# A change to a kernel

A Trainium2 kernel in raw Bass. Each change is traced through the code before it is run; then its result is given, and at the end why.

## The inputs

From the reference program:

~~~python
D_MODEL = 2048
BATCH = 1
SEQ = 512
DEPTH = 1
CHUNK = 64
Q_BLOCK = 128
ROPE_THETA = 10000.0
EPS = 1e-6
MIX_WIDTH = D_MODEL
HEAD_DIM = 128
A_WIDTH = MIX_WIDTH // 2
B_WIDTH = MIX_WIDTH - A_WIDTH
A_HEADS = A_WIDTH // HEAD_DIM
B_HEADS = B_WIDTH // HEAD_DIM
IDX_HEADS = 16
IDX_DIM = 64
TOPK_MAX = 256
SPLITS = (A_WIDTH, A_WIDTH, A_WIDTH, A_WIDTH, IDX_HEADS * IDX_DIM, IDX_DIM, IDX_HEADS,
          B_WIDTH, B_WIDTH, B_WIDTH, B_WIDTH)
N_IN = sum(SPLITS)
DEPTH_2 = 2
SB_HEADS = 8
SB_HEAD_DIM = 128
SB_WIDTH = SB_HEADS * SB_HEAD_DIM
POOL_WINDOWS = (2, 4, 8, 16)
POOL_GROUPS = len(POOL_WINDOWS)
POOL_WIDTH = D_MODEL - SB_WIDTH
POOL_GROUP_DIM = POOL_WIDTH // POOL_GROUPS
MIX_WIDTH_2 = SB_WIDTH + POOL_WIDTH
EVEN_IN = 4 * SB_WIDTH + 2 * POOL_WIDTH
BLOCK_Q = 128
RWKV_HEAD_DIM = 64
RWKV_HEADS = D_MODEL // RWKV_HEAD_DIM
DECAY_LORA = 96
ICLR_LORA = 96
GN_EPS = 64e-5
L2_EPS = 1e-12
LN_EPS = 1e-5
DEEPNORM_ALPHA = (2 * DEPTH_2) ** 0.25
def setup_inputs(seed=0):
    out = dict(first_inputs(seed))
    for name, value in second_inputs(seed + 1).items():
        if name != "x":
            out[name + "_2"] = value
    return out
def setup_inputs(seed=0):
    import zlib
    import numpy as np
    out = dict(_drawn_inputs(seed))
    spreads = {}
    factors = {'ada_b': 4.129,
     'norm_g': 8.0,
     'q_norm_g': 8.0,
     'k_norm_g': 8.0,
     'idx_k_norm_g': 8.0,
     'hgrn_lb_logits': 8.0,
     'hgrn_norm_g': 8.0,
     'ev_pool_scale_2': 4.14,
     'od_w1_2': 8.0,
     'od_w2_2': 8.0,
     'od_a0_2': 8.0,
     'od_k_k_2': 36.091,
     'od_k_a_2': 6.318,
     'od_gn_w_2': 6.85,
     'od_gn_b_2': 25.707}
    for name, (base, spread) in spreads.items():
        noise = np.random.default_rng([zlib.crc32(name.encode()), seed]).standard_normal(out[name].shape)
        drawn = base * np.exp(spread * noise) if base else spread * noise
        out[name] = jnp.asarray(drawn.astype(out[name].dtype))
    for name, factor in factors.items():
        out[name] = (out[name] * factor).astype(out[name].dtype)
    return out
~~~

## The kernel

This version passes the check below. Parts that the changes do not touch are left out, as marked.

~~~python
import math
from contextlib import ExitStack
import numpy as np
import concourse.bass as bass
from concourse import mybir
F32 = mybir.dt.float32
F32R = mybir.dt.float32r
I32 = mybir.dt.int32
ACT = mybir.ActivationFunctionType
ALU = mybir.AluOpType
AX = mybir.AxisListType
P = 128
SEQ = 512
D = 2048
KT = D // P
TB = SEQ // P
SLOTS = 4
SKT = KT // SLOTS
GC = 512
HEADS = 8
HD = 128
IDX_HEADS, IDX_DIM, N_SEL = 16, 64, 128
CH = 64
NCH = SEQ // CH
PAIRS = KT
# ... lines 26 to 29 left out
IDX_SCALE = IDX_DIM ** -0.5
# ... lines 31 to 37 left out
G_HG = G_ATT + HEADS
G_OUT1 = G_HG + HEADS
G_EVA = G_OUT1 + 4
G_POOL = G_EVA + HEADS
G_OUT2 = G_POOL + 4
G_LORA = G_OUT2 + 4
G_RW = G_LORA + 2
G_OUT3 = G_RW + 16
GROUPS = G_OUT3 + 4
COLS = {}
# ... lines 48 to 51 left out
    COLS[_name] = _at
    _at += _n
NCOLS = _at
# ... lines 55 to 68 left out
CAUSAL = sum(ROW_W)
def wait(eng, sem, value):
    if not isinstance(value, int) or value > 0:
        eng.wait_ge(sem, value)
def tile(buf, i):
    return buf[:, bass.ds(i * SEQ, SEQ)]
def build(nc, xT, positions, cols_d, mats_d, causal_i_d, rows_d, band_d, wpool_d, lora_d, ada_d, w_d, out):
    ctx = ExitStack()
    with ctx:
        def sb(name, shape, dt=F32):
            return ctx.enter_context(nc.sbuf_tensor(name, shape, dt))
        def sem(name):
# ... lines 81 to 92 left out
        X = sb("X", [P, KT * SEQ])
        RAW = [sb(f"RAW{r}", [P, SKT * GC]) for r in range(2)]
        NWK = 18
        WK = sb("WK", [P, NWK * SEQ])
        TBL = sb("TBL", [P, CAUSAL + 4 * SEQ])
        COL = sb("COL", [P, NCOLS])
        MOD = sb("MOD", [P, 48])
        LB = sb("LB", [P, 8])
        OMLB = sb("OMLB", [P, 8])
        MAT = sb("MAT", [P, NMATS * P])
# ... lines 103 to 108 stand in the diff
            i = MATS.index(name)
            return MAT[:, i * P:(i + 1) * P]
        def col(name, i=0):
            return COL[:, bass.ds(COLS[name] + i, 1)]
        def wk(i, n=1):
            return WK[:, i * SEQ:(i + n) * SEQ]
# ... lines 115 to 137 left out
        raw_in = [sem(f"raw_in{r}") for r in range(2)]
        wh_ready = sem("wh_ready")
        wl_ready = sem("wl_ready")
        slot_done = sem("slot_done")
        evac_a = sem("evac_a")
        evac_d = sem("evac_d")
        src_ready = sem("src_ready")
        xh_ready = sem("xh_ready")
        xl_ready = sem("xl_ready")
        table_in = sem("table_in")
        band_in = sem("band_in")
        S = {}
        def s(name):
            if name not in S:
                S[name] = sem(name)
            return S[name]
# ... lines 154 to 189 left out
        def ada_dve(dve, cg, b):
            wait(dve, row_sum, cg - 1)
            for k in range(SLOTS):
# ... lines 193 to 198 left out
                else:
                    nc.vector.scalar_tensor_tensor(ada_sum(b), w, c, ada_sum(b), ALU.mult,
                                                   ALU.add).then_inc(ada_added, 1)
        def pe_slot(pe, G, k, refill=None, tiles=4, bank=None):
            bank = PJ if bank is None else bank
            g = SLOTS * G + k
            if refill is not None:
                wait(pe, xl_ready, KT * refill + SKT * (k + 1))
            wait(pe, wl_ready, g + 1)
            for n in range(tiles):
                for j in range(SKT):
# ... lines 210 to 213 left out
                    first, last = k == 0 and j == 0, k == SLOTS - 1 and j == SKT - 1
# ... lines 215 to 217 left out
            m.then_inc(slot_done, 1)
        def pe_group(pe, G, steps=None, refill=None, tiles=4, bank=None, ago=0):
            wait(pe, evac_a, G - ago)
            wait(pe, evac_d, G - ago)
            for k in range(SLOTS):
                pe_slot(pe, G, k, refill, tiles, bank)
                if steps is not None:
                    steps(k)
            if steps is not None:
                steps(4)
        def act_split(act, G, k):
            g = SLOTS * G + k
            wait(act, raw_in[k % 2], 16 * (2 * G + k // 2 + 1))
            wait(act, slot_done, g - 1)
            nc.scalar.activation(WH[k % 2][:, :, :], RAW[k % 2][:, :].rearrange("p (j n) -> p j n", j=SKT),
                                 ACT.Copy).then_inc(wh_ready, 1)
        def dve_split(dve, G, k):
            g = SLOTS * G + k
            wait(dve, wh_ready, g + 1)
            nc.vector.tensor_tensor(WL[k % 2][:, :, :], RAW[k % 2][:, :].rearrange("p (j n) -> p j n", j=SKT),
# ... lines 238 to 246 stand in the diff
            wait(act, slot_done, SLOTS * (G + 1))
            evac()
# ... lines 249 to 261 stand in the diff
            wait(dve, slot_done, SLOTS * (G + 1))
            evac()
# ... lines 264 to 269 stand in the diff
            for kt in tiles:
                wait(act, src_ready, KT * e + kt + 1)
                if kt % SKT == 0:
                    wait(act, slot_done, SLOTS * (G - 1) + kt // SKT + 1)
                nc.scalar.activation(tile(XH, kt), src(kt), ACT.Copy).then_inc(xh_ready, 1)
        def dve_refill(dve, e, src, tiles=range(KT)):
            for kt in tiles:
                wait(dve, xh_ready, KT * e + kt + 1)
                nc.vector.tensor_tensor(tile(XL, kt), src(kt), tile(XH, kt).bitcast(F32),
                                        ALU.subtract).then_inc(xl_ready, 1)
        def evac_act_plain(n0, n1, scale0=1.0):
            def f():
                if scale0 != 1.0:
                    nc.scalar.activation(wk(0), PJ[:, 0, :], ACT.Copy, scale=scale0)
                    nc.scalar.activation(wk(1), PJ[:, 1, :], ACT.Copy).then_inc(evac_a, 1)
                else:
                    nc.scalar.activation(WK[:, n0 * SEQ:n1 * SEQ].rearrange("p (b n) -> p b n", n=SEQ),
                                         PJ[:, n0:n1, :], ACT.Copy).then_inc(evac_a, 1)
            return f
        def evac_dve_plain(n0, n1):
            def f():
                nc.vector.tensor_copy(WK[:, n0 * SEQ:n1 * SEQ].rearrange("p (b n) -> p b n", n=SEQ),
                                      PJ[:, n0:n1, :]).then_inc(evac_d, 1)
# ... lines 293 to 330 left out
        def att_act(act, h, k):
            if k == 0:
                wait(act, s("at_stat"), h + 1)
                nc.scalar.activation(wk(6, 2).rearrange("p (b n) -> p b n", n=SEQ), AB[:, 0:2, :], ACT.Sqrt,
                                     bias=SC[:, 0:1]).then_inc(s("at_sd"), 1)
# ... lines 336 to 452 left out
        def qi_act(act, u, k):
            if k == 1:
                for n in range(32):
# ... lines 456 to 458 left out
                    nc.scalar.activation(wk(13 + n % 2)[:, 0:ROW_W[b]], AB[:, n % 4, 0:ROW_W[b]], ACT.Relu,
                                         scale=IDX_SCALE).then_inc(ix("relu"), 1)
# ... lines 461 to 561 left out
        def hg_pe(pe, h, k):
            if k == 1:
                wait(pe, hg("scaled"), h + 1)
                wait(pe, s("mix_done"), HEADS + h)
                transpose_blocks(AB[:, 0, :], wk(2))
                transpose_blocks(AB[:, 1, :], wk(10))
                for bank, z in ((2, 9), (3, 14)):
                    for t in range(TB):
                        ts = slice(t * P, (t + 1) * P)
                        m = nc.tensor.matmul(AB[:, bank, ts], wk(z)[:, ts], wk(z)[:, ts], start=True, stop=True)
                m.then_inc(hg("tok"), 1)
            elif k == 2:
                wait(pe, hg("v"), h + 1)
                wait(pe, hg("kl"), h + 1)
                for t in range(TB):
                    ts = slice(t * P, (t + 1) * P)
                    nc.tensor.matmul(AB[:, 2, ts], wk(12)[:, ts], wk(11)[:, ts], start=True, stop=True)
                for t in range(TB):
                    m = nc.tensor.matmul(AB[:, t // 2, (t % 2) * 2 * P:(t % 2 + 1) * 2 * P],
                                         wk(8)[:, t * P:(t + 1) * P], VP(t), start=True, stop=True)
                m.then_inc(hg("prod"), 1)
            elif k == 3:
                wait(pe, hg("state"), h + 1)
                for t in range(TB):
                    ts = slice(t * P, (t + 1) * P)
                    nc.tensor.matmul(AB[:, 3, ts], wk(17)[:, ts], wk(9)[:, ts], start=True, stop=True)
                    for c in (2 * t, 2 * t + 1):
                        if c:
                            cs = slice(c * CH, (c + 1) * CH)
                            m = nc.tensor.matmul(AB[:, 3, cs], ST(c), wk(13)[:, cs], start=False,
                                                 stop=True, skip_group_check=True)
                m.then_inc(hg("o"), 1)
            elif k == 4:
                wait(pe, hg("sq"), h + 1)
                nc.tensor.matmul(AB[:, 0, :], mat("mean128"), wk(11), start=True, stop=True).then_inc(hg("ms"), 1)
        def hg_act(act, h, k):
            if k == 0:
                hg_act_decays(act, h)
            elif k == 1:
                wait(act, hg("tok"), h + 1)
                nc.scalar.activation(wk(8), AB[:, 1, :], ACT.Copy).then_inc(hg("kl"), 1)
            elif k == 3:
                wait(act, hg("o"), h + 1)
                nc.scalar.activation(wk(10), AB[:, 3, :], ACT.Copy)
                nc.scalar.activation(wk(11), AB[:, 3, :], ACT.Square).then_inc(hg("sq"), 1)
            elif k == 4:
                wait(act, hg("ms"), h + 1)
                nc.scalar.activation(wk(12), AB[:, 0, :], ACT.Sqrt, bias=SC[:, 0:1]).then_inc(hg("sd"), 1)
        def hg_dve(dve, h, k):
# ... lines 611 to 650 left out
        def out_act(act, g, n, gate, bank):
            def f():
                wait(act, s("res_added"), g)
                for j in (2, 3):
                    scale = MOD[:, bass.ds(32 + n + j, 1)] if gate else 1.0
# ... lines 656 to 694 left out
        def ln_act(act, l):
# ... lines 696 to 701 left out
            for kt in range(KT):
                wait(act, s("ln_scaled"), KT * l + kt + 1)
                nc.scalar.activation(tile(X, kt), tile(X, kt), ACT.Identity, scale=col("ln_g", KT * l + kt),
                                     bias=col("ln_b", KT * l + kt)).then_inc(s("ln_out"), 1)
# ... lines 706 to 715 left out
                nc.vector.tensor_tensor(tile(X, kt), tile(X, kt), RSTD, ALU.mult).then_inc(s("ln_scaled"), 1)
# ... lines 717 to 725 left out
        def sb_pe(pe, h, k):
# ... lines 727 to 735 left out
            elif k == 2:
                wait(pe, sk("sp"), h + 1)
                for kb in range(TB):
                    more = kb < TB - 1
# ... lines 740 to 771 left out
        def sb_dve(dve, h, k):
# ... lines 773 to 775 left out
            elif k == 1:
                z, a, sp = (WK[:, i * SEQ:i * SEQ + CAUSAL] for i in (4, 7, 10))
# ... lines 778 to 814 left out
        def pool_pe(pe, g, k):
# ... lines 816 to 832 left out
            elif k == 2:
# ... lines 834 to 839 left out
                m.then_inc(pk("mixed"), 1)
# ... lines 841 to 848 left out
        def pool_dve(dve, g, k):
# ... lines 850 to 852 left out
            elif k == 2:
                wait(dve, pk("mixed"), g + 1)
                wait(dve, pk("gs"), g + 1)
                for d in range(2):
# ... lines 857 to 873 stand in the diff
        def rw_act(act, n, bank):
            def f():
                wait(act, s("rk_stored"), 16 * n)
                nc.scalar.activation(blocks4(wk(0, 2)), bank[:, 0:2, :], ACT.Copy).then_inc(evac_a, 1)
            return f
        def rw_dve(dve, n, bank):
            def f():
                wait(dve, s("rk_stored"), 16 * n)
                nc.vector.tensor_copy(blocks4(wk(2, 2)), bank[:, 2:4, :]).then_inc(evac_d, 1)
            return f
        def ws(i, n=1):
            buf, first = ((WS, 0) if i < 48 else (RAW[0], 48) if i < 52 else (RAW[1], 52) if i < 56 else
                          (TBL, 54) if i < 58 else (WK, 42))
            return buf[:, (i - first) * SEQ:(i - first + n) * SEQ]
# ... lines 888 to 891 left out
        bank = lambda i: PJ[:, i, :] if i < 4 else AB[:, i - 4, :]
# ... lines 893 to 899 left out
        own = lambda a, f: a[rows(f), :].rearrange("p (c n) -> p c n", n=CH)
        diag = lambda a, f: a[rows(f)].rearrange("p (c n) -> p c n", n=P)[:, :, f * CH:(f + 1) * CH]
        (T_R, T_KEY, T_V, T_G, T_LOGW, T_A, T_B, T_BP, T_EB, T_EBP, T_EN, T_KK, T_NORM, T_K2, T_BONUS, T_RR,
         T_AKK, T_SG, T_WX, T_GS) = range(20)
        T_K, T_D, T_E, T_VT = 20, 22, 24, 26
# ... lines 905 to 911 left out
        LEVELS = 5
        L2_SHIFT = 20
# ... lines 914 to 920 stand in the diff
        def wv_pool(pool, p):
            pool.wait_ge(wv("nt_sb"), p + 1)
            for i in range(LEVELS):
                if i == 1:
                    pool.wait_ge(wv("xy"), 11 * p + 2)
                if i >= 2:
                    pool.wait_ge(wv("wm"), 10 * p + 2 * i - 2)
                nc.gpsimd.tensor_tensor(by_mat(ws(T_L[i % 2], 2)), by_mat(ws(T_N, 2)), mats8(f"lev{i + 2}t"),
                                        ALU.mult).then_inc(wv("lmask"), 1)
        def wv_load(sp, p):
            for m in range(4):
                sp.dma_start(ws(m), rkvg_d[m, bass.ds(p, 1), :, :].rearrange("a p n -> (a p) n")
                               ).then_inc(wv("in"), 16)
            sp.dma_start(LW2.rearrange("p (j n) -> p j n", j=2),
                           lora_d.rearrange("p (j n) -> p j n", j=2)[:, :, bass.ds(p * P, P)]
                           ).then_inc(wv("in"), 16)
# ... lines 937 to 946 left out
        def act_inputs(act, q, part):
# ... lines 948 to 955 left out
            elif part == 3:
                act.wait_ge(wv("ssm"), q + 1)
                nc.scalar.activation(ws(T_NORM), ws(T_NORM), ACT.Ln, scale=2.0 ** L2_SHIFT)
# ... lines 959 to 964 stand in the diff
                nc.scalar.activation(ws(T_EB), ws(T_B), ACT.Exp)
                nc.scalar.activation(DECN, ws(T_B)[:, CH - 1:SEQ:CH], ACT.Exp).then_inc(wv("exps"), 1)
        def dve_inputs(dve, q, part):
            V, STT, TS = nc.vector.tensor_tensor, nc.vector.scalar_tensor_tensor, nc.vector.tensor_scalar
            if part == 0:
                dve.wait_ge(wv("in"), 80 * q + 80)
                TS(ws(T_KK), ws(T_KEY), col("k_k", q), None, ALU.mult).then_inc(wv("kk"), 1)
            elif part == 2:
                dve.wait_ge(wv("sig"), q + 1)
                TS(ws(T_LOGW), ws(T_LOGW), -math.exp(-0.5), None, ALU.mult)
                TS(ws(T_K2), ws(T_A), 1.0, col("k_a", q), ALU.subtract, ALU.mult)
                dve.drain()
                nc.vector.tensor_tensor_scan(ws(T_B), RSET, ws(T_LOGW), 0.0, ALU.mult, ALU.add)
                STT(ws(T_K2), ws(T_K2), 1.0, ws(T_KEY), ALU.add, ALU.mult)
                dve.drain()
                V(ws(T_BP), ws(T_B), ws(T_LOGW), ALU.subtract).then_inc(wv("sums"), 1)
                dve.wait_ge(wv("ss"), q + 1)
                TS(ws(T_NORM), bank(6), L2_EPS ** 2, None, ALU.max).then_inc(wv("ssm"), 1)
            elif part == 3:
                STT(ws(T_BONUS), ws(T_R), col("r_k", q), ws(T_K2), ALU.mult, ALU.mult)
                dve.wait_ge(wv("rnorm"), q + 1)
# ... lines 986 to 998 stand in the diff
        def products(b, lhs, rhs, done, width=P):
# ... lines 1000 to 1002 left out
            m.then_inc(done, 1)
# ... lines 1004 to 1036 left out
        def dve_first_blocks(dve, q):
            V = nc.vector.tensor_tensor
# ... lines 1039 to 1048 left out
            V(by_mat(ws(T_Y, 2)), mats8("ident"), by_mat(ws(T_Y, 2)), ALU.subtract).then_inc(wv("xy"), 2)
        def dve_masks(dve, q):
            V = nc.vector.tensor_tensor
# ... lines 1052 to 1057 left out
            dve.drain().then_inc(wv("bt_sb"), 1)
        def dve_last_inputs(dve, q):
            V = nc.vector.tensor_tensor
# ... lines 1061 to 1064 left out
            dve.drain().then_inc(wv("free"), 1)
        def wv_pe(pe, p, more):
            for i in range(LEVELS):
                lvl = T_L[i % 2]
                pe.wait_ge(wv("lmask"), LEVELS * p + i + 1)
                for f in range(2):
                    pe.wait_ge(wv("xy"), 11 * p + 2 + (2 * (i - 1) + f + 1 if i else 0))
# ... lines 1072 to 1074 left out
                    m.then_inc(wv("wm"), 1)
                if i == 0:
                    pe.wait_ge(wv("bt_sb"), p + 1)
# ... lines 1078 to 1083 stand in the diff
                    pe.wait_ge(wv("w_sb"), 10 * p + 2 * i + f + 1)
                    for c in range(4 * f, 4 * f + 4):
                        if i < LEVELS - 1:
                            nc.tensor.matmul(bank(2 + f)[:, (c % 4) * CH:(c % 4 + 1) * CH], wc(T_Y, c), wx(T_WX, c),
                                             start=True, stop=True)
                        m = nc.tensor.matmul(bc(4, c), wc(T_W, c), wc(T_Y, c), start=True, stop=True)
# ... lines 1090 to 1096 stand in the diff
            products(2, lambda c: wc(T_P, c), lambda c: wx(T_RD, c), wv("fg"), CH)
            pe.wait_ge(wv("q_sb"), p + 1)
# ... lines 1099 to 1120 left out
            if more:
                pe_matrices(pe, p + 1, 6)
            pe.wait_ge(wv("osq"), p + 1)
# ... lines 1124 to 1130 stand in the diff
            for i in range(LEVELS):
                for f in range(2):
                    act.wait_ge(wv("wm"), 10 * p + 2 * i + f + 1)
# ... lines 1134 to 1138 left out
                    m.then_inc(wv("w_sb"), 1)
                if i == 0:
                    act.wait_ge(wv("r1m"), p + 1)
                    nc.scalar.activation(two(ws(T_R1, 2)), banks(6), ACT.Copy).then_inc(wv("r1"), 1)
                if more:
                    act_inputs(act, p + 1, i)
            act.wait_ge(wv("pq"), 2 * p + 1)
            nc.scalar.activation(two(ws(T_P, 2)), banks(2), ACT.Copy).then_inc(wv("p_sb"), 1)
# ... lines 1147 to 1155 left out
            nc.scalar.activation(ws(T_O2), ws(T_O2), ACT.Exp, scale=-0.5).then_inc(wv("ors"), 1)
        def wv_dve(dve, p, more):
            V, STT = nc.vector.tensor_tensor, nc.vector.scalar_tensor_tensor
            for i in range(LEVELS):
                for f in range(2):
                    dve.wait_ge(wv("ym"), 10 * p + 2 * i + f + 1)
                    if i < LEVELS - 1:
                        V(xh_(T_X, f), xh_(T_X, f), bank(2 + f)[:, 0:SEQ // 2], ALU.subtract)
                    m = V(wh(T_Y, f), wh(T_Y, f), bank(4 + f), ALU.subtract)
                    if i < LEVELS - 1 or f:
# ... lines 1166 to 1176 stand in the diff
            V(ws(T_REFF), ws(T_RR), bank(2), ALU.subtract)
            dve.wait_ge(wv("fg"), 3 * p + 3)
            V(by_mat(ws(T_GG, 2)), bm(6), DEC.unsqueeze(2).to_broadcast([P, NCH, P]), ALU.mult)
            dve.drain().then_inc(wv("fgr"), 1)
            for c in range(1, NCH - 1):
                dve.wait_ge(wv("hop"), 6 * p + c)
                STT(wc(T_S, c + 1), bank(c % 2)[:, 0:P], DEC[:, c:c + 1], wc(T_GG, c), ALU.mult,
                    ALU.add).then_inc(wv("st"), 1)
# ... lines 1185 to 1189 left out
            V(ws(T_O), ws(T_O), bank(2), ALU.subtract).then_inc(wv("oc"), 1)
            if more:
                dve_masks(dve, p + 1)
            dve.wait_ge(wv("ors"), p + 1)
# ... lines 1194 to 1197 left out
            V(tile(WK, p), ws(T_O), ws(T_GS), ALU.mult).then_inc(wv("done"), 1)
# ... lines 1199 to 1205 left out
        def _(sp):
            sp.dma_start(COL[:, :], cols_d).then_inc(cols_in, 16)
            for k in range(SLOTS):
                sp.dma_start(WK[:, k * 4 * SEQ:(k + 1) * 4 * SEQ], ada_d[0, k]).then_inc(ada_in[k], 16)
            sp.dma_start(MAT[:, :], mats_d).then_inc(consts_in, 16)
            sp.dma_start(CI[:, :], causal_i_d).then_inc(consts_in, 16)
            sp.dma_start(MASK.bitcast(I32)[:, 0:SEQ], positions).then_inc(consts_in, 16)
            for q in range(4):
                sp.dma_start(X[:, q * 4 * SEQ:(q + 1) * 4 * SEQ].rearrange("p (k n) -> p k n", n=SEQ),
                             xT.rearrange("(k p) n -> p k n", p=P)[:, q * 4:(q + 1) * 4, :]).then_inc(x_in, 16)
            with sp.Fori(1, ADA_GROUPS) as cg:
                for k in range(SLOTS):
                    sp.wait_ge(ada_used, SLOTS * (cg - 1) + (k + 1))
                    sp.wait_ge(ada_added, SLOTS * (cg - 1) + (k + 1))
# ... lines 1220 to 1222 left out
            for k in range(SLOTS):
                wait(sp, wl_ready, k - 1)
                sp.dma_start(RAW[k % 2][:, :], w_d[0, k]).then_inc(raw_in[k % 2], 16)
            def w_load(G):
                for k in range(SLOTS):
                    sp.wait_ge(wl_ready, SLOTS * G + (k - 1))
                    sp.dma_start(RAW[k % 2][:, :], w_d[bass.ds(G, 1), k, :, :].rearrange("a p n -> (a p) n")
                                 ).then_inc(raw_in[k % 2], 16)
            with sp.Fori(1, G_OUT3) as G:
                w_load(G)
            sp.wait_ge(s("rk_stored"), 256)
            sp.wait_ge(wl_ready, SLOTS * G_OUT3)
            sp.wait_ge(slot_done, SLOTS * G_OUT3)
            wv_load(sp, 0)
            with sp.Fori(0, PAIRS - 1) as p:
                sp.wait_ge(wv("free"), p + 1)
                wv_load(sp, p + 1)
            sp.wait_ge(wv("done"), PAIRS)
            with sp.Fori(G_OUT3, GROUPS) as G:
                w_load(G)
            for kt in range(KT):
                sp.wait_ge(s("ln_out"), KT + kt + 1)
                sp.dma_start(out[kt], tile(X, kt)).then_inc(s("out_stored"), 16)
            sp.wait_ge(s("out_stored"), 16 * KT)
        @block.gpsimd
        def _(pool):
            pool.wait_ge(ix("roped"), 2)
            pool.dma_start(RESET, rows_d[:, 0:SEQ]).then_inc(table_in, 16)
            pool.wait_ge(s("mix_done"), HEADS)
            pool.dma_start(BAND, band_d).then_inc(band_in, 16)
            pool.wait_ge(s("mix_done"), 2 * HEADS)
            for g in range(4):
                wait(pool, s("res_added"), g)
                src = xT.rearrange("(k p) n -> p k n", p=P)
                pool.dma_start(blocks4(wk(0, 4)), src[:, 4 * g:4 * g + 4, :]).then_inc(s("res_in"), 16)
                pool.wait_ge(s("res_added"), g + 1)
                pool.dma_start(x1_d[4 * g:4 * g + 4].rearrange("k p n -> p k n"),
                               blocks4(X[:, 4 * g * SEQ:4 * (g + 1) * SEQ])).then_inc(s("res_stored"), 16)
            for g in range(4):
                pool.wait_ge(s("mix_done"), PBASE if g == 0 else PBASE + g)
                pool.dma_start(WP, wpool_d[g]).then_inc(pk("w_in"), 16)
            pool.wait_ge(s("mix_done"), PBASE + 4)
            pool.wait_ge(s("res_stored"), 64)
            for g in range(4):
                wait(pool, s("res_added"), 4 + g)
                pool.dma_start(blocks4(wk(0, 4)), x1_d[4 * g:4 * g + 4].rearrange("k p n -> p k n")
                               ).then_inc(s("res_in"), 16)
            for n in range(16):
                m, g = n // 4, n % 4
                pool.wait_ge(evac_a, G_RW + n + 1)
                pool.wait_ge(evac_d, G_RW + n + 1)
                pool.dma_start(rkvg_d[m, 4 * g:4 * g + 4].rearrange("k p n -> p k n"),
                               blocks4(wk(0, 4))).then_inc(s("rk_stored"), 16)
            pool.wait_ge(s("rk_stored"), 256)
            pool.wait_ge(wl_ready, SLOTS * G_OUT3)
            pool.wait_ge(slot_done, SLOTS * G_OUT3)
            pool.dma_start(RSET, rows_d[:, 0:SEQ]).then_inc(s("reset_in"), 16)
            nc.gpsimd.memset(ws(T_K, 8), 0.0).then_inc(wv("zero"), 1)
            nc.gpsimd.memset(ws(T_W, 2), 0.0).then_inc(wv("zero"), 1)
# ... lines 1282 to 1284 left out
        def _(pe):
# ... lines 1286 to 1297 left out
            with pe.Fori(1, HEADS) as h:
                pe_group(pe, G_ATT + h, steps=lambda k: att_pe(pe, h - 1, k))
# ... lines 1300 to 1314 stand in the diff
            pe_group(pe, G_POOL, steps=lambda k: sb_pe(pe, HEADS - 1, k))
            with pe.Fori(1, 4) as g:
                pe_group(pe, G_POOL + g, steps=lambda k: pool_pe(pe, g - 1, k))
            for k in range(5):
                pool_pe(pe, 3, k)
            pe_out(G_OUT2, 3)
            ln_pe(pe, 0)
            pe_group(pe, G_LORA, refill=4, tiles=1)
            pe_group(pe, G_LORA + 1, refill=5, tiles=1, bank=AB, ago=1)
            with pe.Fori(0, 4) as m:
                for g in range(4):
                    pe_group(pe, G_RW + 4 * m + g, refill=6 + m if g == 0 else None, bank=(PJ, AB)[g % 2], ago=1)
            pe.wait_ge(evac_a, G_OUT3)
            pe.wait_ge(evac_d, G_OUT3)
            for i in range(LEVELS):
                pe_inputs(pe, 0, i)
            for i in range(8):
                pe_matrices(pe, 0, i)
            with pe.Fori(0, PAIRS - 1) as p:
                wv_pe(pe, p, True)
            wv_pe(pe, PAIRS - 1, False)
            pe_out(G_OUT3, 10)
            ln_pe(pe, 1)
        @block.scalar
        def _(act):
            act.wait_ge(cols_in, 16)
            nc.scalar.activation(SILU, COL[:, COLS["c"]:COLS["c"] + KT], ACT.Silu).then_inc(silu_c, 1)
            for kt in range(KT):
# ... lines 1343 to 1345 left out
                nc.scalar.activation(wk(16 + kt % 2), tile(X, kt), ACT.Square).then_inc(x_sq, 1)
# ... lines 1347 to 1353 left out
            nc.scalar.activation(wk(16), AB[:, 0, :], ACT.Sqrt, bias=SC[:, 0:1]).then_inc(x_sd, 1)
            nc.scalar.activation(SMALL[:, 64:80], COL[:, COLS["lb0"]:COLS["lb0"] + 16], ACT.Exp)
            nc.scalar.drain().then_inc(mod_done, 1)
            with act.Fori(2, ADA_GROUPS // 2) as i:
# ... lines 1358 to 1364 stand in the diff
            act_group(act, G_QI + 1, evac_act_plain(0, 2), steps=lambda k: qi_act(act, 0, k))
# ... lines 1366 to 1370 left out
            act_group(act, G_HG, evac_act_plain(0, 2), steps=lambda k: att_act(act, HEADS - 1, k),
                      pre=lambda: hg_act_pre(act, 0, G_HG))
# ... lines 1373 to 1385 stand in the diff
            with act.Fori(1, HEADS) as h:
                act_group(act, G_EVA + h, evac_act_plain(0, 2, ATT_SCALE), steps=lambda k: sb_act(act, h - 1, k),
                          pre=lambda: sb_act_pre(act, h, G_EVA + h))
# ... lines 1389 to 1394 left out
                pool_act(act, 3, k)
# ... lines 1396 to 1401 stand in the diff
                      steps=lambda k: k < SLOTS and mix_act(act, 5, k, G_LORA + 1))
            act_group(act, G_LORA + 1, lambda: nc.scalar.drain().then_inc(evac_a, 1),
# ... lines 1404 to 1414 left out
            act_matrices(act, 0)
            with act.Fori(0, PAIRS - 1) as p:
# ... lines 1417 to 1423 stand in the diff
                    act_group(act, G_OUT3 + 2 * i + j, out_act(act, 8 + 2 * i + j, 8 * i + 4 * j, False, b))
            for j, b in enumerate((PJ, AB)):
# ... lines 1426 to 1428 left out
        def _(dve):
            nc.vector.memset(SC[:, 0:1], RMS_EPS)
            nc.vector.memset(SC[:, 1:2], LN_EPS)
# ... lines 1432 to 1438 stand in the diff
            dve.drain()
# ... lines 1440 to 1481 left out
            nc.vector.scalar_tensor_tensor(MOD[:, 16:32], MOD[:, 16:32], 1.0,
                                           COL[:, COLS["norm_g"]:COLS["norm_g"] + 16], ALU.add, ALU.mult)
            dve.drain()
# ... lines 1485 to 1491 stand in the diff
            dve_group(dve, G_QI + 1, evac_dve_plain(2, 4), steps=lambda k: qi_dve(dve, 0, k))
# ... lines 1493 to 1495 left out
            dve_group(dve, G_HG, evac_dve_plain(2, 4), steps=lambda k: att_dve(dve, HEADS - 1, k),
                      pre=lambda: hg_dve_pre(dve, 0))
# ... lines 1498 to 1512 stand in the diff
            dve_group(dve, G_EVA, evac_dve_plain(2, 4))
            with dve.Fori(1, HEADS) as h:
                dve_group(dve, G_EVA + h, evac_dve_plain(2, 4), steps=lambda k: sb_dve(dve, h - 1, k))
# ... lines 1516 to 1520 left out
            dve.drain().then_inc(src_ready, KT)
            dve_refill(dve, 3, lambda kt: tile(X, kt))
            nc.vector.memset(SUM, 0.0)
            dve.drain()
            dve_out(G_OUT2, 4, 2)
            ln_dve(dve, 0)
            dve.wait_ge(s("ln_out"), KT)
            for k in range(SLOTS):
                mix_dve(dve, 4, k)
            dve_group(dve, G_LORA, lambda: dve.drain().then_inc(evac_d, 1),
                      steps=lambda k: k < SLOTS and mix_dve(dve, 5, k))
            dve_group(dve, G_LORA + 1, lambda: nc.vector.tensor_copy(TA, AB[:, 0, :]).then_inc(evac_d, 1),
                      steps=lambda k: k < SLOTS and mix_dve(dve, 6, k))
            with dve.Fori(0, 3) as m:
                for g in range(4):
                    dve_group(dve, G_RW + 4 * m + g, rw_dve(dve, 4 * m + g, (PJ, AB)[g % 2]),
                              steps=(lambda k: k < SLOTS and mix_dve(dve, 7 + m, k)) if g == 3 else None)
            for g in range(4):
# ... lines 1539 to 1545 stand in the diff
            dve_masks(dve, 0)
            dve_last_inputs(dve, 0)
            with dve.Fori(0, PAIRS - 1) as p:
                wv_dve(dve, p, True)
# ... lines 1550 to 1556 stand in the diff
                    G = G_OUT3 + 2 * i + j
                    dve_group(dve, G, out_dve(dve, 8 + 2 * i + j, 8 * i + 4 * j, 3, b, G))
            for j, b in enumerate((PJ, AB)):
                G = G_OUT3 + 2 + j
# ... lines 1561 to 1666 left out
~~~

## The check

Each version is built for the chip and then run in the instruction-level simulator with its race detector on. The run must end, and the outputs must be finite and agree with the reference within bounds. A version can fail by a data race, a semaphore race, a deadlock, NaN or inf, wrong values, a read of memory that it has not written, or a refusal by the build. The simulator fills memory that was never written with NaN and refuses most reads of bytes that still belong to an earlier tile. The race detector takes semaphore waits and drains, with what follows from them, as order. Queue order serves between TensorE's matmuls and transposes, except in the row-tile case below; on another engine it does not order a compute instruction's write after an earlier compute instruction's read, whatever the distance. It also counts as data races, when nothing orders them, two engines on one PSUM bank and 32-partition quadrant, reads included; two matmuls from different row tiles of one tiling mode into one bank and quadrant; and two Pool instructions in which different Q7 cores both read or both write the same 16 partitions, the cores being counted from each operand's start partition. A wait on an engine's compute instruction covers its earlier compute instructions. Most reads of SBUF or PSUM bytes last written under another tensor's name are refused, padding included.

## Change 1, to the kernel above

~~~diff
--- before.py
+++ after.py
@@ -103,6 +103,7 @@
         SMALL = sb("SMALL", [P, 128])
         CI = sb("CI", [P, 3 * P], I32)
         SC = sb("SC", [P, 8])
+        OMU = sb("OMU", [P, 6 * KT])
         PJ = ctx.enter_context(nc.psum_tensor("PJ", [P, 4, SEQ], F32))
         AB = ctx.enter_context(nc.psum_tensor("AB", [P, 4, SEQ], F32))
         def mat(name):
@@ -238,9 +239,9 @@
                                     WH[k % 2][:, :, :].bitcast(F32), ALU.subtract).then_inc(wl_ready, 1)
         def act_group(act, G, evac, steps=None, pre=None, last=False):
             for k in range(SLOTS):
-                if k < SLOTS - 1:
+                if 0 < k < SLOTS - 1:
                     act_split(act, G, k + 1)
-                elif not last:
+                elif k and not last:
                     act_split(act, G + 1, 0)
                 if k < SLOTS - 1 and steps is not None:
                     steps(k)
@@ -249,13 +250,15 @@
             if steps is not None:
                 steps(3)
                 steps(4)
+            if not last:
+                act_split(act, G + 1, 1)
             if pre is not None:
                 pre()
         def dve_group(dve, G, evac, steps=None, pre=None, last=False):
             for k in range(SLOTS):
-                if k < SLOTS - 1:
+                if 0 < k < SLOTS - 1:
                     dve_split(dve, G, k + 1)
-                elif not last:
+                elif k and not last:
                     dve_split(dve, G + 1, 0)
                 if k < SLOTS - 1 and steps is not None:
                     steps(k)
@@ -264,6 +267,8 @@
             if steps is not None:
                 steps(3)
                 steps(4)
+            if not last:
+                dve_split(dve, G + 1, 1)
             if pre is not None:
                 pre()
         def act_refill(act, e, src, G, tiles=range(KT)):
@@ -857,17 +862,21 @@
                     nc.vector.scalar_tensor_tensor(tile(X, HEADS + 2 * g + d), AB[:, d, :], col("pscale", 2 * g + d),
                                                    wk(14 + d), ALU.mult, ALU.mult)
                 dve.drain().then_inc(s("mix_done"), 1)
+        s("mix_scaled")
+        ZERO = SC[:, 5:6]
         def mix_act(act, e, k, G):
-            act_refill(act, e, lambda kt: wk(8 + kt % 4), G, range(SKT * k, SKT * (k + 1)))
+            for kt in range(SKT * k, SKT * (k + 1)):
+                wait(act, xl_ready, KT * e + kt - 7)
+                nc.scalar.activation(wk(4 + kt % 8), tile(X, kt), ACT.Identity, bias=ZERO,
+                                     scale=OMU[:, bass.ds(KT * (e - 4) + kt, 1)]).then_inc(s("mix_scaled"), 1)
+            act_refill(act, e, lambda kt: wk(4 + kt % 8), G, range(SKT * k, SKT * (k + 1)))
         def mix_dve(dve, e, k):
             for kt in range(SKT * k, SKT * (k + 1)):
-                x, d = tile(X, kt), wk(4 + kt % 4)
-                nc.vector.tensor_tensor(d[:, 1:SEQ], x[:, 0:SEQ - 1], x[:, 1:SEQ], ALU.subtract)
-                nc.vector.tensor_scalar(d[:, 0:1], x[:, 0:1], -1.0, None, ALU.mult)
-                dve.drain()
-                nc.vector.scalar_tensor_tensor(wk(8 + kt % 4), d, col("mu", KT * (e - 4) + kt), x, ALU.mult,
-                                               ALU.add).then_inc(src_ready, 1)
-            dve_refill(dve, e, lambda kt: wk(8 + kt % 4), range(SKT * k, SKT * (k + 1)))
+                mixed = wk(4 + kt % 8)[:, 1:SEQ]
+                wait(dve, s("mix_scaled"), KT * (e - 4) + kt + 1)
+                nc.vector.scalar_tensor_tensor(mixed, tile(X, kt)[:, 0:SEQ - 1], col("mu", KT * (e - 4) + kt),
+                                               mixed, ALU.mult, ALU.add).then_inc(src_ready, 1)
+            dve_refill(dve, e, lambda kt: wk(4 + kt % 8), range(SKT * k, SKT * (k + 1)))
         TW, TA = TBL[:, 4 * SEQ:5 * SEQ], TBL[:, 5 * SEQ:6 * SEQ]
         LORA = 96
         s("rk_stored")
@@ -914,7 +923,7 @@
         wv = lambda n: s("wv_" + n)
         for name in ("in", "lora", "sig", "kk", "kksq", "ss", "ssm", "rnorm", "sums", "exps",
                      "bonus", "expanded", "free", "tok", "tok_sb", "nt", "am", "am_sb", "bt", "gh", "nt_sb",
-                     "lmask", "xy", "bt_sb", "wm", "w_sb", "ym", "xy_sb", "r1m", "r1", "pq", "p_sb",
+                     "lmask", "xy", "bt_sb", "wm", "w_sb", "ym", "r1m", "r1", "pq", "p_sb",
                      "q_sb", "fg", "fgr", "rr", "hop", "st", "om", "o", "omean", "oc", "osq", "ovar", "ors", "done",
                      "zero"):
             wv(name)
@@ -959,6 +968,7 @@
                 act.drain()
                 nc.scalar.activation(ws(T_NORM), ws(T_NORM), ACT.Exp, scale=-0.5,
                                      bias=SC[:, 4:5]).then_inc(wv("rnorm"), 1)
+            elif part == 4:
                 act.wait_ge(wv("sums"), q + 1)
                 nc.scalar.activation(ws(T_EBP), ws(T_BP), ACT.Exp)
                 nc.scalar.activation(ws(T_EN), ws(T_B), ACT.Exp, scale=-1.0)
@@ -986,13 +996,14 @@
                 V(ws(T_KK), ws(T_KK), ws(T_NORM), ALU.mult)
                 dve.drain()
                 V(ws(T_AKK), ws(T_KK), ws(T_A), ALU.mult)
+            elif part == 4:
+                dve.drain()
                 dve.wait_ge(wv("exps"), q + 1)
                 for f in range(2):
                     V(diag(ws(T_K, 2), f), own(ws(T_KK), f), own(ws(T_EBP), f), ALU.mult)
-            elif part == 4:
-                dve.drain()
+                    V(diag(ws(T_D, 2), f), own(ws(T_AKK), f), own(ws(T_EN), f), ALU.mult)
+            elif part == 5:
                 for f in range(2):
-                    V(diag(ws(T_D, 2), f), own(ws(T_AKK), f), own(ws(T_EN), f), ALU.mult)
                     V(diag(ws(T_E, 2), f), own(ws(T_K2), f), own(ws(T_EN), f), ALU.mult)
                     m = nc.vector.tensor_copy(diag(ws(T_VT, 2), f), own(ws(T_V), f))
                 m.then_inc(wv("expanded"), 1)
@@ -1078,6 +1089,7 @@
                     products(6, lambda c: wc(T_KE, c), lambda c: wc(T_VV, c), wv("r1m"))
                     pe.wait_ge(wv("free"), p + 1)
                     pe.wait_ge(wv("r1"), p + 1)
+                    pe.wait_ge(wv("ors"), p)
                 elif more:
                     pe_inputs(pe, p + 1, i)
                 for f in range(2):
@@ -1090,7 +1102,6 @@
                     m.then_inc(wv("ym"), 1)
             pe.wait_ge(wv("xy"), 11 * p + 11)
             products(2, lambda c: wc(T_Y, c), lambda c: wc(T_KT, c), wv("pq"))
-            pe.wait_ge(wv("xy_sb"), p + 1)
             products(4, lambda c: wc(T_Y, c), lambda c: wc(T_R1, c), wv("pq"))
             pe.wait_ge(wv("p_sb"), p + 1)
             products(0, lambda c: wc(T_P, c), lambda c: wc(T_DT, c), wv("fg"))
@@ -1124,7 +1135,6 @@
             nc.tensor.matmul(bank(2), mat("mean64"), ws(T_O2), start=True, stop=True).then_inc(wv("ovar"), 1)
             if more:
                 pe_matrices(pe, p + 1, 7)
-                pe.wait_ge(wv("ors"), p + 1)
         def state(c):
             return wc(T_GG, 0) if c == 1 else wc(T_S, c)
         def wv_act(act, p, more):
@@ -1166,11 +1176,12 @@
                         m.then_inc(wv("xy"), 1)
                 if more and i < 4:
                     dve_inputs(dve, p + 1, i)
-            dve.drain().then_inc(wv("xy_sb"), 1)
             if more:
                 dve_inputs(dve, p + 1, 4)
             dve.wait_ge(wv("pq"), 2 * p + 2)
             nc.vector.tensor_scalar(two(ws(T_Q, 2)), banks(4), -1.0, None, ALU.mult).then_inc(wv("q_sb"), 1)
+            if more:
+                dve_inputs(dve, p + 1, 5)
             dve.wait_ge(wv("fg"), 3 * p + 1)
             V(by_mat(ws(T_F, 2)), mats8("ident"), bm(0), ALU.subtract)
             dve.wait_ge(wv("fg"), 3 * p + 2)
@@ -1300,15 +1311,16 @@
             pe_group(pe, G_HG, steps=lambda k: att_pe(pe, HEADS - 1, k))
             with pe.Fori(1, HEADS) as h:
                 pe_group(pe, G_HG + h, steps=lambda k: hg_pe(pe, h - 1, k))
-            for k in range(5):
-                hg_pe(pe, HEADS - 1, k)
-            def pe_out(G0, refill):
-                pe_group(pe, G0, refill=refill, bank=PJ, ago=1)
+            def pe_out(G0, refill, steps=None):
+                pe_group(pe, G0, refill=refill, bank=PJ, ago=1, steps=steps)
                 pe_group(pe, G0 + 1, bank=AB, ago=1)
                 with pe.Fori(1, 2) as i:
                     pe_group(pe, G0 + 2 * i, bank=PJ, ago=1)
                     pe_group(pe, G0 + 2 * i + 1, bank=AB, ago=1)
-            pe_out(G_OUT1, 1)
+            def last_hg_pe(k):
+                for j in ((0, 1), (2, 3, 4), (), (), ())[k]:
+                    hg_pe(pe, HEADS - 1, j)
+            pe_out(G_OUT1, 1, last_hg_pe)
             pe_group(pe, G_EVA, refill=2)
             with pe.Fori(1, HEADS) as h:
                 pe_group(pe, G_EVA + h, steps=lambda k: sb_pe(pe, h - 1, k))
@@ -1358,7 +1370,8 @@
                 for b in range(2):
                     ada_act(act, 2 * i + b, b)
             act.wait_ge(consts_in, 48)
-            act_split(act, 0, 0)
+            for k in range(2):
+                act_split(act, 0, k)
             act_refill(act, 0, lambda kt: tile(X, kt), 0)
             act_group(act, G_KW, evac_act_plain(0, 1), pre=lambda: kw_act_pre(act))
             act_group(act, G_QI, evac_act_plain(0, 2), steps=lambda k: kw_act(act, k))
@@ -1373,13 +1386,17 @@
             with act.Fori(1, HEADS) as h:
                 act_group(act, G_HG + h, evac_act_plain(0, 2), steps=lambda k: hg_act(act, h - 1, k),
                           pre=lambda: hg_act_pre(act, h, G_HG + h))
-            for k in range(5):
-                hg_act(act, HEADS - 1, k)
+            for k in range(3):
+                act_refill(act, 1, lambda kt: tile(X, kt), G_OUT1, range(SKT * k, SKT * (k + 1)))
+                if k == 0:
+                    hg_act(act, HEADS - 1, 0)
+                hg_act(act, HEADS - 1, k + 1)
+            hg_act(act, HEADS - 1, 4)
             def act_out(G0, done, gate):
                 with act.Fori(0, 2) as i:
                     for j, bank in enumerate((PJ, AB)):
                         act_group(act, G0 + 2 * i + j, out_act(act, done + 2 * i + j, 8 * i + 4 * j, gate, bank))
-            act_refill(act, 1, lambda kt: tile(X, kt), G_OUT1)
+            act_refill(act, 1, lambda kt: tile(X, kt), G_OUT1, range(KT - SKT, KT))
             act_out(G_OUT1, 0, True)
             act_refill(act, 2, lambda kt: tile(X, kt), G_EVA)
             act_group(act, G_EVA, evac_act_plain(0, 2, ATT_SCALE), pre=lambda: sb_act_pre(act, 0, G_EVA))
@@ -1396,6 +1413,7 @@
             act_refill(act, 3, lambda kt: tile(X, kt), G_OUT2)
             act_out(G_OUT2, 4, False)
             ln_act(act, 0)
+            act.drain()
             for k in range(SLOTS):
                 mix_act(act, 4, k, G_LORA)
             act_group(act, G_LORA, lambda: nc.scalar.activation(TW, PJ[:, 0, :], ACT.Tanh).then_inc(evac_a, 1),
@@ -1417,7 +1435,8 @@
                 wv_act(act, p, True)
             wv_act(act, PAIRS - 1, False)
             act.wait_ge(wv("done"), PAIRS)
-            act_split(act, G_OUT3, 0)
+            for k in range(2):
+                act_split(act, G_OUT3, k)
             act_refill(act, 10, lambda kt: wk(kt), G_OUT3)
             with act.Fori(0, 1) as i:
                 for j, b in enumerate((PJ, AB)):
@@ -1432,7 +1451,9 @@
             nc.vector.memset(SC[:, 2:3], GN_EPS)
             nc.vector.memset(SC[:, 3:4], 1.0)
             nc.vector.memset(SC[:, 4:5], 0.5 * 20 * math.log(2))
+            nc.vector.memset(SC[:, 5:6], 0.0)
             dve.wait_ge(cols_in, 16)
+            nc.vector.tensor_scalar(OMU[:, :], COL[:, COLS["mu"]:COLS["mu"] + 6 * KT], -1.0, 1.0, ALU.mult, ALU.add)
             dve.wait_ge(consts_in, 48)
             dve.wait_ge(silu_c, 1)
             nc.vector.tensor_copy(MASK[:, SEQ:2 * SEQ], MASK.bitcast(I32)[:, 0:SEQ])
@@ -1485,7 +1506,8 @@
             for kt in range(KT):
                 nc.vector.tensor_scalar(tile(X, kt), tile(X, kt), MOD[:, 16 + kt:17 + kt], MOD[:, kt:kt + 1],
                                         ALU.mult, ALU.add).then_inc(src_ready, 1)
-            dve_split(dve, 0, 0)
+            for k in range(2):
+                dve_split(dve, 0, k)
             dve_refill(dve, 0, lambda kt: tile(X, kt))
             dve_group(dve, G_KW, evac_dve_plain(1, 2))
             dve_group(dve, G_QI, evac_dve_plain(2, 4), steps=lambda k: kw_dve(dve, k))
@@ -1498,15 +1520,20 @@
             with dve.Fori(1, HEADS) as h:
                 dve_group(dve, G_HG + h, evac_dve_plain(2, 4), steps=lambda k: hg_dve(dve, h - 1, k),
                           pre=lambda: hg_dve_pre(dve, h))
-            for k in range(5):
-                hg_dve(dve, HEADS - 1, k)
+            dve.drain().then_inc(src_ready, KT - 1)
+            for k in range(3):
+                dve_refill(dve, 1, lambda kt: tile(X, kt), range(SKT * k, SKT * (k + 1)))
+                if k == 0:
+                    hg_dve(dve, HEADS - 1, 0)
+                hg_dve(dve, HEADS - 1, k + 1)
+            hg_dve(dve, HEADS - 1, 4)
             def dve_out(G0, done, kind):
                 with dve.Fori(0, 2) as i:
                     for j, bank in enumerate((PJ, AB)):
                         G = G0 + 2 * i + j
                         dve_group(dve, G, out_dve(dve, done + 2 * i + j, 8 * i + 4 * j, kind, bank, G))
-            dve.drain().then_inc(src_ready, KT)
-            dve_refill(dve, 1, lambda kt: tile(X, kt))
+            dve.drain().then_inc(src_ready, 1)
+            dve_refill(dve, 1, lambda kt: tile(X, kt), range(KT - SKT, KT))
             dve_out(G_OUT1, 0, 1)
             dve.drain().then_inc(src_ready, KT)
             dve_refill(dve, 2, lambda kt: tile(X, kt))
@@ -1539,7 +1566,7 @@
                 dve_group(dve, G_RW + 12 + g, rw_dve(dve, 12 + g, (PJ, AB)[g % 2]), last=g == 3)
             dve.wait_ge(s("reset_in"), 16)
             dve.wait_ge(wv("zero"), 2)
-            for i in range(LEVELS):
+            for i in range(6):
                 dve_inputs(dve, 0, i)
             dve_rr(dve, 0)
             dve_first_blocks(dve, 0)
@@ -1550,7 +1577,8 @@
             wv_dve(dve, PAIRS - 1, False)
             nc.vector.memset(SUM, 0.0)
             dve.drain().then_inc(src_ready, KT)
-            dve_split(dve, G_OUT3, 0)
+            for k in range(2):
+                dve_split(dve, G_OUT3, k)
             dve_refill(dve, 10, lambda kt: wk(kt))
             with dve.Fori(0, 1) as i:
                 for j, b in enumerate((PJ, AB)):
~~~

### Trace

1. The diff, in order.
 - `OMU` [128, 96] fp32 is added in SBUF.
 - `act_group`/`dve_group`: split (G,1) moves from k = 0 of group G to the end of group G-1, before `pre`.
 - `mix_act`/`mix_dve`: ACT writes (1-mu)x into `wk(4 + kt % 8)`, DVE adds mu·x_prev in place; new semaphore `mix_scaled`.
 - `xy_sb` is removed. ACT exps move to part 4. DVE part 3 is cut; part 4 writes `T_K`, `T_D`; new part 5 writes `T_E`, `T_VT`.
 - PE waits `ors` at p in level 0 of the next pair, not p+1 at the end.
 - Last hgrn head: PE runs it inside group `G_OUT1`, ACT/DVE between parts of refill 1.
 - Splits (0,1) and (G_OUT3,1) are added up front; `SC[:,5]` and `OMU` get writers; one `act.drain()`.

2. New memory. `OMU` grows a partition by 384 bytes; the total cannot be formed from the printed lines. Its writer is `tensor_scalar(OMU, COL mu, -1.0, 1.0, mult, add)` after `cols_in`, giving 1-mu for 96 columns. The largest read is KT*(9-4)+15 = 95, inside. `SC[:,5:6]` is memset first. ACT's first `mix_act` follows many waits on DVE (`src_ready`, `ln_scaled`), so both are ordered. Per-partition scale and bias are legal on ScalarE.

3. Split (G,1), start. `act_split(act,0,1)` waits `raw_in[1]` ≥ 16 and `slot_done` ≥ 0 (skipped). SP loads k = 0 and 1 with no `wl_ready` bound above 0. k = 2 waits `wl_ready` ≥ 1, met by `dve_split(0,0)`. Clean.

4. Split, a middle group. At the end of G, ACT waits `raw_in[1]` ≥ 16(2(G+1)+1); SP issues that load at `wl_ready` ≥ 4(G+1), which DVE reaches with split (G+1,0)'s predecessor (G,3). `slot_done` ≥ 4(G+1) was already waited for the evacuation, so WH[1] is free. DVE waits `wh_ready` ≥ 4(G+1)+2, produced by ACT after its steps(4). Can ACT's steps(4) need DVE past that point? DVE runs its own steps 3 and 4 first, and PE has no `pre`. No cycle.

5. Does the moved split drop an order? The former DVE wait on (G,1) also covered ACT's `pre`; now it covers only the evacuation and steps 3, 4. DVE's steps(0) would need another wait that covers anything ACT writes in `pre`. Those bodies are left out; printed steps such as `hg_pe` k = 1 (`hg("scaled")`), k = 2 (`v`, `kl`) and `att_act` k = 0 wait by name. Left open as a hidden risk.

6. Split, end. With `last` true neither (G+1,0) nor (G+1,1) is issued. For G_OUT3 both splits come after ACT's `wv("done")` wait; SP loads k = 2 at `wl_ready` ≥ 4·G_OUT3+1. The count holds.

7. Mix arithmetic. Column 0: before, mu·(-x0)+x0; now (1-mu)x0. Others: before mu(x_prev-x)+x; now (1-mu)x+mu·x_prev. Equal up to rounding.

8. Mix order. Slot kt % 8 was last read for kt-8, whose XL completion brings `xl_ready` to KT*e+kt-7, exactly the ACT wait. e = 4, kt = 0: 57 ≤ 64. e = 4, kt = 8: 65, from DVE's refill of tile 0 in `mix_dve` k = 0, which needs only ACT's k = 0. e = 9, kt = 15: 152, from tile 7. ACT's own earlier read is covered, as that XL waited `xh_ready`. DVE reads ACT's write after `mix_scaled` ≥ KT*(e-4)+kt+1; ACT rereads after `src_ready`, including column 0 through the chain. X written by `ln_act` and reread on ACT is closed by `act.drain()`; DVE's X read is covered by the later `mix_scaled`.

9. Mix inside groups. In G_LORA, ACT k = 2 waits `xl_ready` ≥ 81, from DVE steps(0), itself fed by ACT steps(0) after `slot_done` ≥ 4G+1. For e = 6, kt = 0, 89 comes from e = 5 tile 8, DVE steps(2) of the earlier group. It advances.

10. Last hgrn head, counts. `src_ready` is 16, plus 15 gives 31. Tiles 0 to 11 wait at most 28; tile 14 waits 31; tile 15 waits 32, given by `drain().then_inc(src_ready, 1)` after `hg_dve(…,4)`. Head 7's output is tile 15, and tiles 0 to 14 precede the first drain.

11. Its order on PE. Slot 0 needs `xl_ready` ≥ 20 (DVE refill 0–3, before `hg_dve` 0) and split 0. Then `hg_pe` 0, 1. Slot 1 needs `xl_ready` ≥ 24: DVE does it after `hg_dve` 1, whose `tok` is already issued; ACT's refill 4–7 follows `hg_act` 1. Its weights need split (G_OUT1,1), now issued in the previous group. Then `hg_pe` 2, 3, 4 wait `state` and `sq`; before `hg_act` 3, ACT has only refill 8–11, which depends on nothing newer. Slot 2 waits split 2, after ACT's and DVE's part 4. No cycle appears.

12. PSUM there. `ago=1` asks only `evac_a` ≥ G_OUT1-1, while PJ was filled by group G_OUT1-1. Could slot 0 overwrite an unread PJ? `xl_ready` ≥ 20 follows DVE's evacuation and, through `xh_ready`, ACT's. AB is reused by G_OUT1+1 after slot 2's `wl_ready`, behind both engines' `hg` part 4. Both banks are ordered.

13. `xy_sb` removed. Increments per pair: 2 + 8 + 1 = 11, the last on level 4, f = 1, after both subtractions reading banks 4 and 5. PE already waits `xy` ≥ 11p+11 before `products(2…)` and `products(4…)`. That wait covers the removed one.

14. Parts 4 and 5. DVE part 4 starts with a drain, covering part 3's `T_KK`, `T_AKK`. It waits `exps`, from ACT part 4 in level 4, which needs only `sums` from DVE part 2. Part 5 waits for nothing and follows `q_sb`; PE can reach that point because the `pq` products precede it. `expanded` arrives later, yet PE could not have waited for it within the levels earlier either, as it came after them already. ACT's next part 4 Exp into `T_EN` waits for the next `sums`, behind part 5; its Square into `T_O2`, the same buffer, waits for `oc`, also behind part 5. DVE's prologue is `range(6)`; ACT's prologue lines are left out, while its pair loop passes i through 4.

15. `ors`. It guards ACT's read of bank 2 by the variance. The next writes to bank 2 are the level-0 X products, directly after `ors` ≥ p. At p = 0 the wait is for 0; at p = 15 it is for 15, reached by pair 14. `products(6…)` is behind `bt_sb`; the level-0 `wm` products are behind `lmask`, which follows ACT's `nt_sb`. Their bank lines are left out.

16. Weighing. The counts, banks and in-place mix all close. The riskiest new access is ACT's overwrite of `wk(4 + kt % 8)`, closed by `wait(act, xl_ready, KT * e + kt - 7)`. What remains is hidden ordering around `pre`, a possible race only. The forecast is a pass.

Verdict before the run: it passes the check (chance of passing: 77 in 100).

### Result

The version passed the check.

## Why change 1 passed

A near version failed with a data race:

~~~text
RaceCondition: Single-core race (core 0)
READ(X) without proper synchronization with prior op WRITE(X) which is Activation instruction #664, but this READ is only synchronized with Activation instructions through #663.
Prior Instruction I-8545 : ACT Activation wait:S[ln_scaled]>=1 out=[dt.float32@X_set:[[8192, 128], [1, 512]]] in=[dt.float32@X_set:[[8192, 128], [1, 512]], dt.float32@COL_set+348:[[382, 128], [1, 1]], dt.float32@COL_set+316:[[382, 128], [1, 1]], 0] func=ActivationFunctionType.Identity  update:S[ln_out]++1
[cut]
~~~

From that version to this one (the hunks that bear on the fault; 15 others are left out):

~~~diff
--- before.py
+++ after.py
@@ -1434,6 +1414,5 @@
             act_out(G_OUT2, 4, False)
             ln_act(act, 0)
-            if ngroups <= G_LORA:
-                return
+            act.drain()
             for k in range(SLOTS):
                 mix_act(act, 4, k, G_LORA)
~~~

The easiest place to break is the boundary between `ln_act` and `mix_act`. Before this change DVE alone read X for the mix, behind `dve.wait_ge(s("ln_out"), KT)`; ACT read only the blend buffers. Now ACT itself reads `tile(X, kt)` just after writing it with `ln_act`. For e = 4, kt = 0 the only wait is `xl_ready` ≥ 57, and refill 3 already brought that semaphore to 64, so it orders nothing in `ln_act`. `act.drain()` after `ln_act(act, 0)` is what completes those writes.

The near version has `if ngroups <= G_LORA: return` there and no drain. Its message names an Activation write of X tile 0, `I-8545`, waiting `ln_scaled` ≥ 1 and incrementing `ln_out`: the write of that tile by the activation printed in `ln_act`. The reader is cut off; likely it is the first `mix_act` activation. The message's rule is that the read was synchronised only through #663 while the write is #664; with ACT as the reader, same-engine issue order did not count.

The other risks close by count: `xl_ready` ≥ KT*e+kt-7 frees slot kt % 8, `src_ready` runs 16, 31, 32, and `xy` ≥ 11p+11 covers the removed `xy_sb` wait.

On a chip. No chip run of this version is shown, and a pass in the simulator leaves that open.

The trace in hindsight. The forecast was right. Step 8 decided it, with "closed by `act.drain()`"; the near version's run bears this out. Recounted: 57 against 64, 65, 152, 81, 89; `src_ready` 16, 31, 32; 11 `xy` increments per pair; `ors` 15 at the last pair. Step 16 ranks the `wk` overwrite as the riskiest access, while the near run broke at the X reread. Step 5 (what `pre` writes), step 10 (head 7 giving tile 15), step 14 (ACT's prologue) and step 15 (banks of the `wm` products) rested on left-out lines; the pass settles those doubts for the checker only.

To carry over. When work moves to the engine that itself wrote the operand, check that a drain or a wait on that write stands between them; a wait whose count was reached before the write, here `xl_ready` ≥ 57 against 64, orders nothing.
